# A change to a kernel

A Trainium2 kernel in Tile for eight cores. Each change is traced through the code before it is run; then its result is given, and at the end why.

## The inputs

From the reference program:

~~~python
D_MODEL = 2048
BATCH = 1
SEQ = 256
DEPTH = 1
MLA_HEADS = 8
MLA_Q_RANK = 512
MLA_KV_RANK = 256
MLA_NOPE_DIM = 128
MLA_ROPE_DIM = 64
MLA_V_DIM = 128
MLA_QK_DIM = MLA_NOPE_DIM + MLA_ROPE_DIM
MLA_Q_BLOCK = 128
MOBA_HEADS = 8
MOBA_HEAD_DIM = 128
MOBA_BLOCK = 256
MOBA_TOPK = 3
MOBA_Q_CHUNK = 32
MLA_WIDTH = MLA_HEADS * MLA_V_DIM
MOBA_WIDTH = MOBA_HEADS * MOBA_HEAD_DIM
MIX_WIDTH = MLA_WIDTH + MOBA_WIDTH
IN_SPLITS = (MLA_Q_RANK, MLA_KV_RANK, MLA_ROPE_DIM, MOBA_WIDTH, MOBA_WIDTH, MOBA_WIDTH)
IN_PROJ_DIM = sum(IN_SPLITS)
FFN_DIM = 5632
ROPE_THETA = 10000.0
NORM_EPS = 1e-6
NEG_INF = -1e30
kernel_name = "hymba_mla_moba_macaron_block"
_drawn_inputs = setup_float32
def setup_float32(seed: int = 0) -> dict:
    key = jax.random.key(0)
    ks = jax.random.split(key, 24)
    def w(k, fan_in, fan_out):
        return jax.random.normal(k, (DEPTH, fan_in, fan_out), jnp.float32) * fan_in ** -0.5
    def g(k, n):
        return 1.0 + 0.02 * jax.random.normal(k, (DEPTH, n), jnp.float32)
    return {
        "x": jax.random.normal(ks[0], (BATCH, SEQ, D_MODEL), jnp.float32),
        "ffn1_pre_g": g(ks[1], D_MODEL),
        "ffn1_w_gate": w(ks[2], D_MODEL, FFN_DIM),
        "ffn1_w_up": w(ks[3], D_MODEL, FFN_DIM),
        "ffn1_w_down": w(ks[4], FFN_DIM, D_MODEL),
        "ffn1_post_g": g(ks[5], D_MODEL),
        "mix_pre_g": g(ks[6], D_MODEL),
        "w_in": w(ks[7], D_MODEL, IN_PROJ_DIM),
        "mla_q_norm_g": g(ks[8], MLA_Q_RANK),
        "mla_kv_norm_g": g(ks[9], MLA_KV_RANK),
        "mla_w_uq": w(ks[10], MLA_Q_RANK, MLA_HEADS * MLA_QK_DIM),
        "mla_w_ukv": w(ks[11], MLA_KV_RANK, MLA_HEADS * (MLA_NOPE_DIM + MLA_V_DIM)),
        "mla_out_g": g(ks[12], MLA_WIDTH),
        "moba_out_g": g(ks[13], MOBA_WIDTH),
        "w_out": w(ks[14], MIX_WIDTH, D_MODEL),
        "mix_post_g": g(ks[15], D_MODEL),
        "ffn2_pre_g": g(ks[16], D_MODEL),
        "ffn2_w_gate": w(ks[17], D_MODEL, FFN_DIM),
        "ffn2_w_up": w(ks[18], D_MODEL, FFN_DIM),
        "ffn2_w_down": w(ks[19], FFN_DIM, D_MODEL),
        "ffn2_post_g": g(ks[20], D_MODEL),
    }
def setup_float32(seed=0):
    import zlib
    import numpy as np
    out = dict(_drawn_inputs(seed))
    spreads = {}
    factors = {'ffn1_pre_g': 3.056,
     'ffn1_post_g': 4.423,
     'mla_q_norm_g': 6.387,
     'mla_kv_norm_g': 4.056,
     'mla_out_g': 22.667,
     'moba_out_g': 21.73,
     'mix_post_g': 10.629,
     'ffn2_pre_g': 19.875,
     'ffn2_post_g': 35.069}
    for name, (base, spread) in spreads.items():
        noise = np.random.default_rng([zlib.crc32(name.encode()), seed]).standard_normal(out[name].shape)
        drawn = base * np.exp(spread * noise) if base else spread * noise
        out[name] = __import__('jax').numpy.asarray(drawn.astype(out[name].dtype))
    for name, factor in factors.items():
        out[name] = (out[name] * factor).astype(out[name].dtype)
    return out
def setup_inputs():
    return {k: jnp.asarray(v).astype(jnp.bfloat16) for k, v in setup_float32(0).items()}
~~~

## The kernel

This version passes the check below.

~~~python
import contextlib
import heapq
import numpy as np
import ml_dtypes
from concourse import mybir
import concourse.bass as bass
BF = mybir.dt.bfloat16
F16 = mybir.dt.float16
F32 = mybir.dt.float32
I32 = mybir.dt.int32
AF = mybir.ActivationFunctionType
ALU = mybir.AluOpType
AXC = ("core_a", "core_b", "hbm")
GROUP = [list(range(8))]
EPS = 1e-6
NEG = -1e30
CHUNKS = [(0, 256), (256, 256), (512, 192)]
def input_shard_spec():
    return {
        "ffn1_w_gate": (None, None, AXC),
        "ffn1_w_up": (None, None, AXC),
        "ffn1_w_down": (None, AXC, None),
        "ffn2_w_gate": (None, None, AXC),
        "ffn2_w_up": (None, None, AXC),
        "ffn2_w_down": (None, AXC, None),
        "mla_w_uq": (None, None, AXC),
        "mla_w_ukv": (None, None, AXC),
        "mla_out_g": (None, AXC),
        "moba_out_g": (None, AXC),
        "w_out": (None, None, AXC),
    }
def _consts():
    ident = np.eye(128, dtype=np.float32)
    rot = np.zeros((128, 128), np.float32)
    for m in range(64):
        rot[m + 64, m] = -1.0
        rot[m, m + 64] = 1.0
    kst = np.zeros((128, 128), np.float32)
    for m in range(32):
        kst[m, m] = kst[m + 32, m + 32] = 1.0
        kst[m + 32, m + 64] = -1.0
        kst[m, m + 96] = 1.0
    mask = np.where(np.arange(128)[None, :] <= np.arange(128)[:, None], 0.0, NEG)
    dup = np.kron(np.ones((2, 2)), np.eye(64))
    cb = np.concatenate([ident, rot, kst, mask, dup], axis=1).astype(ml_dtypes.bfloat16)
    def tables(dim):
        inv = (1.0 / (10000.0 ** (np.arange(0, dim, 2, dtype=np.float32) / dim))).astype(np.float32)
        ang = np.arange(256, dtype=np.float32)[None, :] * inv[:, None]
        c = np.concatenate([np.cos(ang), np.cos(ang)], axis=0)
        s = np.concatenate([np.sin(ang), np.sin(ang)], axis=0)
        return c, s
    blk = np.kron(np.eye(16), np.ones((8, 8))) / 4096.0
    m16 = np.kron(np.eye(16), np.ones((8, 1)))
    c1, s1 = tables(128)
    c2, s2 = tables(64)
    cf = np.concatenate([c1, s1, blk, m16, np.concatenate([c2, s2], axis=0)], axis=1)
    return cb, cf.astype(np.float32)
class _Sched:
    def __init__(self):
        self.free = {"P": 0.0, "V": 0.0, "A": 0.0}
        self.ev, self.blocked, self.heap, self.n = {}, {}, [], 0
    def spawn(self, gen, t):
        heapq.heappush(self.heap, (t, self.n, gen))
        self.n += 1
    def signal(self, key, t):
        self.ev[key] = t
        for g, t0 in self.blocked.pop(key, []):
            self.spawn(g, max(t, t0))
    def run(self):
        while self.heap:
            t, _, g = heapq.heappop(self.heap)
            self.now = t
            while True:
                try:
                    k, v, *w = g.send(None)
                except StopIteration:
                    break
                if k == "S":
                    self.signal(v, t)
                    continue
                if k == "E":
                    if v in self.ev:
                        if self.ev[v] <= t:
                            continue
                        t = self.ev[v]
                    else:
                        self.blocked.setdefault(v, []).append((g, t))
                        break
                elif k == "T":
                    t = max(t, v)
                elif k == "X":
                    t += v
                else:
                    s = max(t, self.free[k])
                    self.free[k] = s + v
                    t = s + v + (w[0] if w else 0.13)
                self.spawn(g, t)
                break
        assert not self.blocked, list(self.blocked)
def kernel(tc, ins, outs):
    nc = tc.nc
    cb_np, cf_np = _consts()
    cb_d = nc.inline_tensor(cb_np, "c_bf")
    cf_d = nc.inline_tensor(cf_np, "c_f32")
    pid = nc.sync.partition_id()
    E = mybir.EngineType
    with contextlib.ExitStack() as st:
        wp = st.enter_context(tc.sbuf_pool(name="w", bufs=1))
        ap = st.enter_context(tc.sbuf_pool(name="a", bufs=2))
        pp = st.enter_context(tc.psum_pool(name="ps", bufs=5))
        def big(h, name):
            return pp.tile([128, 512], F32, name=f"{name}_{h}", tag="big", bufs=4)
        def T(h, shape, dt, name, tag, bufs):
            return ap.tile(shape, dt, name=f"{name}_{h}", tag=f"{tag}_{h}", bufs=bufs)
        def misc(h, shape, dt, name):
            return pp.tile(shape, dt, name=f"{name}_{h}", tag=f"misc_{h}", bufs=2)
        chain = []
        def load(out, in_, ahead=6):
            i = nc.sync.dma_start(out=out, in_=in_)
            if len(chain) >= ahead:
                tc.add_manual_dep(
                    i.ins, chain[-ahead].ins.name,
                    mybir.DependencyInfo(mybir.DependencyClass.Sync, mybir.DependencyReason.DATA),
                    reason="dma throttle")
            chain.append(i)
            return i
        S1 = [wp.tile([128, 1040], F32, name=f"S1_{h}") for h in range(2)]
        S2 = [wp.tile([128, 1152], F32, name=f"S2_{h}") for h in range(2)]
        CT = [wp.tile([128, 8, 128], F16, name=f"CT_{h}") for h in range(2)]
        YR = [wp.tile([128, 256], F16, name=f"YR_{h}") for h in range(2)]
        b16 = lambda t: t[:, 0:1024].bitcast(BF)
        h16 = lambda t: t[:, 0:1024].bitcast(F16)
        xin = [b16(S1[h]) for h in range(2)]
        RV = [b16(S1[h]).rearrange("p (r f) -> p r f", r=8) for h in range(2)]
        HT32 = [S1[h][:].rearrange("p (r f) -> p r f", r=8) for h in range(2)]
        HT = [S1[h][:].bitcast(F16).rearrange("p (r f) -> p r f", r=8) for h in range(2)]
        U1 = [h16(S2[h]).rearrange("p (r f) -> p r f", r=8) for h in range(2)]
        U2f = [S2[h][:].rearrange("p (r f) -> p r f", r=8) for h in range(2)]
        U2 = [S2[h][:].bitcast(F16).rearrange("p (t k) -> p t k", k=18) for h in range(2)]
        OG = [b16(S2[h]).rearrange("p (r f) -> p r f", r=8) for h in range(2)]
        cb = wp.tile([128, 640], BF, name="cb")
        ident, rot, kst, mask, dup = (cb[:, i * 128:(i + 1) * 128] for i in range(5))
        grow = wp.tile([24, 128], BF, name="grow")
        nc.scalar.dma_start(out=cb[:, 0:128], in_=cb_d[:, 0:128])
        load(xin[0], ins["x"][0, 0:128, :])
        nc.scalar.dma_start(out=grow[0:16, :], in_=ins["ffn1_pre_g"][0, :].rearrange("(k p) -> k p", p=128))
        nc.scalar.dma_start(out=grow[16:20, :], in_=ins["mla_q_norm_g"][0, :].rearrange("(k p) -> k p", p=128))
        nc.scalar.dma_start(out=grow[20:22, :], in_=ins["mla_kv_norm_g"][0, :].rearrange("(k p) -> k p", p=128))
        nc.scalar.dma_start(out=grow[22:23, :], in_=ins["mla_out_g"][0:1, :])
        nc.scalar.dma_start(out=grow[23:24, :], in_=ins["moba_out_g"][0:1, :])
        def ffn_weights(n):
            gs, us, ds = [], [], []
            for k in range(16):
                gs.append(wp.tile([128, 704], BF, name=f"g{n}_{k}", tag="wgu", bufs=37))
                us.append(wp.tile([128, 704], BF, name=f"u{n}_{k}", tag="wgu", bufs=37))
            for k in range(12):
                ds.append(wp.tile([128, 1024], BF, name=f"d{n}_{k}", tag="wd", bufs=18))
            return gs, us, ds
        W1 = ffn_weights(1)
        W2 = ffn_weights(2)
        def load_gu(n, W, k, ahead=6):
            rows = slice(k * 128, (k + 1) * 128)
            load(W[0][k][:], ins[f"ffn{n}_w_gate"][0, rows, :], ahead)
            load(W[1][k][:], ins[f"ffn{n}_w_up"][0, rows, :], ahead)
        def load_d(n, W, i, ahead=6):
            j, k = divmod(i, 6)
            r = 128 if k < 5 else 64
            if r < 128:
                nc.gpsimd.memset(W[2][i][r:128, :], 0.0)
            load(W[2][i][0:r, :], ins[f"ffn{n}_w_down"][0, k * 128:k * 128 + r, j * 1024:(j + 1) * 1024], ahead)
        for k in range(3):
            load_gu(1, W1, k)
        load(xin[1], ins["x"][0, 128:256, :])
        for k in range(3, 16):
            load_gu(1, W1, k)
        for i in range(12):
            load_d(1, W1, i)
        LATE = 3
        load(cb[:, 128:640], cb_d[:, 128:640], LATE)
        cf = wp.tile([128, 912], F32, name="cf")
        load(cf[:], cf_d[:, :], LATE)
        cosT, sinT, blk, m16, cmT = cf[:, 0:256], cf[:, 256:512], cf[:, 512:640], cf[:, 640:656], cf[:, 656:912]
        xr = []
        for h in range(2):
            t = wp.tile([128, 256], BF, name=f"xr{h}")
            load(t[:], ins["x"][0, bass.ds(pid * 16 + h * 128, 16), :].rearrange("a (q f) -> (a q) f", f=256), LATE)
            xr.append(t)
        gvec = {}
        for nm in ("ffn1_post_g", "mix_pre_g", "mix_post_g", "ffn2_pre_g", "ffn2_post_g"):
            t = wp.tile([128, 256], BF, name="gv_" + nm)
            load(t[:], ins[nm][0, :].rearrange("(q f) -> q f", f=256).unsqueeze(0).to_broadcast([16, 8, 256]), LATE)
            gvec[nm] = t
        w_uq = wp.tile([128, 4, 192], BF, name="w_uq")
        load(w_uq[:], ins["mla_w_uq"][0].rearrange("(k p) f -> p k f", p=128), LATE)
        w_ukv = wp.tile([128, 2, 256], BF, name="w_ukv")
        load(w_ukv[:], ins["mla_w_ukv"][0].rearrange("(k p) f -> p k f", p=128), LATE)
        w_lat = wp.tile([128, 16, 128], BF, name="w_lat")
        w_q = wp.tile([128, 16, 128], BF, name="w_q")
        w_k = wp.tile([128, 16, 128], BF, name="w_k")
        w_v = wp.tile([128, 16, 128], BF, name="w_v")
        for t, base in ((w_lat, 0), (w_q, 832), (w_k, 1856), (w_v, 2880)):
            for i in range(4):
                load(t[:, i * 4:(i + 1) * 4, :], ins["w_in"][0, i * 512:(i + 1) * 512, bass.ds(pid * 128 + base, 128)].rearrange("(k p) f -> p k f", p=128), LATE)
        w_o = wp.tile([128, 16, 256], BF, name="w_o")
        for i in range(4):
            load(w_o[:, i * 4:(i + 1) * 4, :], ins["w_out"][0, i * 512:(i + 1) * 512, :].rearrange("(k p) f -> p k f", p=128), LATE)
        for k in range(16):
            load_gu(2, W2, k, LATE)
        for i in range(12):
            load_d(2, W2, i, LATE)
        st.enter_context(tc.manual_schedule(engines={E.PE, E.Activation, E.DVE, E.Pool}))
        S = _Sched()
        P = lambda d, l=0.15: ("P", d, l)
        V = lambda d, l=0.13: ("V", d, l)
        A = lambda d, l=0.13: ("A", d, l)
        X = lambda d: ("X", d)
        mm = nc.tensor.matmul
        dve = nc.vector
        ident16 = wp.tile([128, 128], F16, name="ident16")
        ones = wp.tile([128, 1], BF, name="ones")
        dve.memset(ones[:], 1.0)
        ones_q = wp.tile([128, 1], BF, name="ones_q")
        dve.memset(ones_q[:], 0.5 / 512)
        ones_kv = wp.tile([128, 1], BF, name="ones_kv")
        dve.memset(ones_kv[:], 0.5 / 256)
        ones_d = wp.tile([128, 1], F32, name="ones_d")
        dve.memset(ones_d[:], 0.5 / 2048)
        epscol = wp.tile([128, 1], F32, name="epscol")
        dve.memset(epscol[:], 256 * EPS)
        onecol = wp.tile([128, 1], F32, name="onecol")
        dve.memset(onecol[:], 256.0)
        us2 = [wp.tile([128, 144], F32, name=f"us2_{h}") for h in range(2)]
        for h in range(2):
            dve.memset(us2[h][:], 0.0)
        hb3 = [wp.tile([128, 256], BF, name=f"hb3_{h}") for h in range(2)]
        for h in range(2):
            dve.memset(hb3[h][:], 0.0)
        gT = wp.tile([128, 24], F32, name="gT")
        w_uqs = wp.tile([128, 4, 256], F16, name="w_uqs")
        w_ukvs = wp.tile([128, 2, 256], F16, name="w_ukvs")
        gh = {nm: wp.tile([128, 256], F32, name="gh_" + nm) for nm in ("ffn1_post_g", "ffn2_post_g", "G2")}
        kT_n = wp.tile([128, 256], F16, name="kT_n")
        kT_p = wp.tile([128, 256], F16, name="kT_p")
        v_a = wp.tile([128, 2, 128], F16, name="v_a")
        kT_m = wp.tile([128, 256], F16, name="kT_m")
        v_m = wp.tile([128, 2, 128], F16, name="v_m")
        X1 = [wp.tile([128, 256], F32, name=f"x1_{h}") for h in range(2)]
        X2 = [wp.tile([128, 256], F32, name=f"x2_{h}") for h in range(2)]
        X1G = [wp.tile([128, 256], F32, name=f"x1g_{h}") for h in range(2)]
        SC = [wp.tile([128, 2], F32, name=f"sc_{h}") for h in range(2)]
        part = [wp.tile([128, 2048], BF, name=f"part_{h}") for h in range(2)]
        hTt = [wp.tile([128, 6, 128], BF, name=f"hT_{h}") for h in range(2)]
        R2 = [wp.tile([128, 2], F32, name=f"r2_{h}") for h in range(2)]
        def rsqrt2x(h, pairs):
            tmp = [T(h, [128, 1], F32, "nwt", "nwt", 4) for _ in pairs]
            for y, xh in pairs:
                dve.tensor_scalar(y.bitcast(I32), xh.bitcast(I32), -0.5, float(0x5F3759DF - 0x400000), ALU.mult, ALU.add)
            for _ in range(2):
                for (y, xh), a in zip(pairs, tmp):
                    dve.tensor_scalar(a[:], y, y, xh, ALU.mult, ALU.mult)
                for (y, xh), a in zip(pairs, tmp):
                    dve.tensor_scalar(y, a[:], 1.5, y, ALU.subtract, ALU.mult)
            return V(0.95 if len(pairs) == 1 else 1.1)
        cc_box = []
        def send(h, key, out, in_, lat, **kw):
            cc, sems = cc_box
            sem = sems[key]
            inc = cc.remote_dma_broadcast_einops(out, in_, remote_sem=sem, **kw)
            cc.wait_inc(sem, inc, acquire=[out])
            return X(lat)
        def gu_mm(ps, lhs, W, c, k):
            c0, cw = CHUNKS[c]
            mm(ps[:, 0:cw], lhsT=lhs, rhs=W[0][k][:, c0:c0 + cw], start=(k == 0), stop=False)
            mm(ps[:, 256:256 + cw], lhsT=lhs, rhs=W[1][k][:, c0:c0 + cw], start=False, stop=(k == 15))
            return P(2 * cw / 1950, 0.0)
        def silu(h, n, c, ps, r=None):
            c0, cw = CHUNKS[c]
            th = T(h, [128, 256], F32, "th", "th", 2)
            if r is not None:
                yield ("E", ("r2", h))
            nc.scalar.activation(th[:, 0:cw], ps[:, 0:cw], AF.Tanh, scale=0.5 if r is None else r[:, 0:1])
            yield A(0.27)
            dve.scalar_tensor_tensor(th[:, 0:cw], th[:, 0:cw], 1.0, ps[:, 0:cw], ALU.add, ALU.mult)
            yield V(0.4, 0.0)
            hb = hb3[h] if c == 2 else T(h, [128, 256], BF, "hb", "hb", 2)
            dve.scalar_tensor_tensor(hb[:, 0:cw], th[:, 0:cw], 0.5 if r is None else r[:, 1:2], ps[:, 256:256 + cw], ALU.mult, ALU.mult)
            yield V(0.4)
            tp = misc(h, [128, 256], BF, "tp")
            nc.tensor.transpose(tp[:, 0:128], hb[:, 0:128], ident)
            nc.tensor.transpose(tp[:, 128:256], hb[:, 128:256], ident)
            yield P(0.14)
            nc.scalar.copy(hTt[h][:, 2 * c:2 * c + 2, :], tp[:].rearrange("p (k t) -> p k t", t=128))
            yield A(0.27)
            yield ("S", ("hT", n, h, c))
        def dn_evac(h, n, j, ps):
            if j % 2 == 0:
                nc.scalar.copy(part[h][:, j * 512:(j + 1) * 512], ps[:])
                yield A(0.48)
            else:
                dve.tensor_copy(part[h][:, j * 512:(j + 1) * 512], ps[:])
                yield V(0.6)
            yield ("S", ("dn", n, h, j))
        def gu(h, n, c, lhs, W, r=None, arr=None):
            ps = big(h, "gu")
            for k in range(16):
                if arr:
                    yield ("T", arr(k))
                yield gu_mm(ps, lhs(k), W, c, k)
            S.spawn(silu(h, n, c, ps, r), S.now + 0.3)
        def dn(h, n, W, arr=None):
            for c in range(3):
                yield ("E", ("hT", n, h, c))
            for j in range(4):
                ps = big(h, "dn")
                for k in range(6):
                    if arr:
                        yield ("T", arr(j // 2 * 6 + k))
                    mm(ps[:], lhsT=hTt[h][:, k, :], rhs=W[2][j // 2 * 6 + k][:, j % 2 * 512:(j % 2 + 1) * 512], start=(k == 0), stop=(k == 5))
                    yield P(0.263, 0.0)
                S.spawn(dn_evac(h, n, j, ps), S.now + 0.42)
        xT = [h16(S2[h]).rearrange("p (k t) -> p k t", k=16) for h in range(2)]
        def consts():
            yield ("T", 12.4)
            dve.tensor_copy(ident16[:], ident)
            yield V(0.2)
            yield ("T", 13.2)
            gps = misc(0, [128, 24], BF, "gps")
            nc.tensor.transpose(gps[:], grow[:], ident[0:24, 0:24])
            yield P(0.1)
            dve.tensor_copy(gT[:], gps[:])
            yield V(0.1)
            yield ("S", "gT")
        def prep(h, t0):
            yield ("T", t0)
            x = xin[h]
            ss = T(h, [128, 2], F32, "ss1", "ss1", 1)
            nc.scalar.activation(part[h][:, 0:1024], x[:, 0:1024], AF.Square, accum_out=ss[:, 0:1])
            dve.scalar_tensor_tensor(part[h][:, 1024:2048], x[:, 1024:2048], 1.0, x[:, 1024:2048], ALU.mult, ALU.mult, accum_out=ss[:, 1:2])
            yield V(1.1)
            ms = T(h, [128, 1], F32, "ms", "ms", 2)
            dve.tensor_scalar(ms[:], ss[:, 0:1], ss[:, 1:2], 0.5 / 2048, ALU.add, ALU.mult)
            yield V(0.1)
            dve.tensor_scalar(ms[:], ms[:], EPS / 2, None, ALU.add)
            yield V(0.1)
            rr = T(h, [128, 1], F32, "ms", "ms", 2)
            yield rsqrt2x(h, [(rr[:], ms[:])])
            yield ("E", "gT")
            dg = T(h, [128, 128], F16, "dg", "dg", 1)
            dve.tensor_scalar(dg[:], ident16[:], rr[:], None, ALU.mult)
            yield V(0.15)
            for i in range(4):
                tp = misc(h, [128, 4, 128], F32, "xtp")
                for k in range(4):
                    kk = i * 4 + k
                    mm(tp[:, k, :], lhsT=x[:, kk * 128:(kk + 1) * 128], rhs=dg[:], start=True, stop=True)
                yield P(0.35)
                if i % 2 == 0:
                    dve.tensor_tensor(xT[h][:, i * 4:(i + 1) * 4, :], tp[:], gT[:, i * 4:(i + 1) * 4].unsqueeze(2).to_broadcast([128, 4, 128]), ALU.mult)
                    yield V(0.6)
                else:
                    for k in range(4):
                        kk = i * 4 + k
                        nc.scalar.activation(xT[h][:, kk, :], tp[:, k, :], AF.Copy, scale=gT[:, kk:kk + 1])
                    yield A(0.85)
                yield ("S", ("x", h, i))
            yield ("S", ("prep", h))
        def arr_gu1(k):
            return 14.8 + 1.09 * k + (1.6 if k >= 3 else 0)
        def arr_dn1(i):
            return 32.8 + 0.8 * (i + 1)
        def ffn1():
            lhs = [lambda k: xT[0][:, k, :], lambda k: xT[1][:, k, :]]
            ps = [big(0, "gu"), big(0, "gu"), big(0, "gu"), big(1, "gu")]
            LAG = 5
            for k in range(16 + LAG):
                if k < 16:
                    yield ("E", ("x", 0, k // 4))
                    yield ("T", arr_gu1(k))
                    for c in range(3):
                        yield gu_mm(ps[c], lhs[0](k), W1, c, k)
                    if k == 15:
                        for c in range(3):
                            S.spawn(silu(0, 1, c, ps[c]), S.now + 0.3)
                if k >= LAG:
                    yield ("E", ("x", 1, (k - LAG) // 4))
                    yield gu_mm(ps[3], lhs[1](k - LAG), W1, 0, k - LAG)
            S.spawn(silu(1, 1, 0, ps[3]), S.now + 0.3)
            yield from gu(1, 1, 1, lhs[1], W1)
            yield from dn(0, 1, W1, arr_dn1)
            yield from gu(1, 1, 2, lhs[1], W1)
            yield from dn(1, 1, W1)
        def late_consts():
            yield ("E", "open")
            yield ("T", 48.0)
            for i, (o, a, b) in enumerate((("ffn1_post_g", "ffn1_post_g", None), ("ffn2_post_g", "ffn2_post_g", None), ("G2", "mix_post_g", "ffn2_pre_g"))):
                if b is None:
                    nc.gpsimd.tensor_scalar(gh[o][:], gvec[a][:], 0.5, None, ALU.mult)
                else:
                    nc.gpsimd.tensor_tensor(gh[o][:], gvec[a][:], gvec[b][:], ALU.mult)
            for h in range(2):
                j = T(h, [128, 256], F32, "junk", "junk", 2)
                ss = T(h, [128, 1], F32, "ss", "ss", 2)
                nc.scalar.activation(j[:], xr[h][:], AF.Square, accum_out=ss[:])
                yield A(0.4)
                ps = misc(h, [128, 1], F32, "ssp")
                mm(ps[:], lhsT=blk, rhs=onecol[:], start=True, stop=False)
                mm(ps[:], lhsT=blk, rhs=ss[:], start=False, stop=True)
                yield P(0.1)
                yield rsqrt2x(h, [(SC[h][:, 0:1], ps[:])])
                dve.tensor_scalar(SC[h][:, 1:2], SC[h][:, 0:1], SC[h][:, 0:1], 256 * EPS, ALU.mult, ALU.mult)
                yield V(0.1)
            yield ("T", 50.5)
            for i in range(4):
                dve.tensor_scalar(w_uqs[:, i, 0:192], w_uq[:, i, :], gT[:, 16 + i:17 + i], None, ALU.mult)
                yield V(0.18, 0.0)
            dve.tensor_scalar(w_uqs[:, :, 192:224], w_uqs[:, :, 160:192], -1.0, None, ALU.mult)
            dve.tensor_copy(w_uqs[:, :, 224:256], w_uqs[:, :, 128:160])
            yield V(0.2, 0.0)
            for i in range(2):
                dve.tensor_scalar(w_ukvs[:, i, :], w_ukv[:, i, :], gT[:, 20 + i:21 + i], None, ALU.mult)
                yield V(0.2, 0.0)
        def stats(h, src):
            ps = misc(h, [128, 1], F32, "ssp")
            mm(ps[:], lhsT=blk, rhs=epscol[:], start=True, stop=False)
            j = T(h, [128, 256], F32, "junk", "junk", 2)
            ss = T(h, [128, 1], F32, "ss", "ss", 2)
            nc.scalar.activation(j[:], src, AF.Square, accum_out=ss[:])
            yield A(0.4)
            mm(ps[:], lhsT=blk, rhs=ss[:], start=False, stop=True)
            yield P(0.1)
            r = T(h, [128, 1], F32, "rr", "rr", 2)
            yield rsqrt2x(h, [(r[:], ps[:])])
            return r
        def reduce_parts(h, n):
            yield ("E", ("dn", n, h, 2))
            yield ("E", ("dn", n, h, 3))
            yield send(h, f"rv{n}{h}", RV[h], part[h][:], 2.6, rearrange="R (S a) (q f) -> S (a q) R f", sizes=dict(q=8))
            ps = misc(h, [128, 256], F32, "rs")
            for r in range(8):
                mm(ps[:], lhsT=ident, rhs=RV[h][:, r, :], start=(r == 0), stop=(r == 7))
            yield P(1.2)
            return ps
        def shard_to_cols(h, u, us):
            tp = misc(h, [128, 256], F16, "utp")
            for j in range(2):
                nc.tensor.transpose(tp[:, j * 128:(j + 1) * 128], u[:, j * 128:(j + 1) * 128], ident16[:])
            yield P(0.15)
            dve.tensor_copy(us.rearrange("p a (q j) -> p j a q", j=2), tp[:].rearrange("p (j a q) -> p j a q", j=2, q=8))
            yield V(0.35)
        def middle(h):
            rs = yield from reduce_parts(h, 1)
            hg = T(h, [128, 256], F32, "hg", "hg", 2)
            g = stats(h, rs[:])
            yield next(g)
            dve.tensor_tensor(hg[:], rs[:], gh["ffn1_post_g"][:], ALU.mult)
            r = yield from g
            x1 = X1[h]
            dve.scalar_tensor_tensor(x1[:], hg[:], r[:], xr[h][:], ALU.mult, ALU.add)
            yield V(0.4)
            g = stats(h, x1[:])
            yield next(g)
            xg = T(h, [128, 256], F32, "hg", "hg", 2)
            dve.tensor_tensor(xg[:], x1[:], gvec["mix_pre_g"][:], ALU.mult)
            r = yield from g
            u = T(h, [128, 256], F16, "u", "u", 1)
            dve.tensor_scalar(u[:], xg[:], r[:], None, ALU.mult)
            yield V(0.25)
            us = T(h, [128, 256], F16, "us", "us", 1)
            yield from shard_to_cols(h, u[:], us[:].rearrange("p (a k) -> p a k", k=16))
            yield send(h, f"U1{h}", U1[h], us[:], 2.5, repeat="R p f -> S p R f")
            S.spawn(moba(h), S.now + 1.2)
            dve.scalar_tensor_tensor(X1G[h][:], x1[:], SC[h][:, 0:1], gvec["ffn2_pre_g"][:], ALU.mult, ALU.mult)
            yield from mla(h)
            yield from project(h)
            yield from second_norm(h)
        def u1(h):
            Uk = U1[h].rearrange("p r (a k) -> p (r a) k", k=16)
            return lambda k: Uk[:, :, k]
        send32 = [wp.tile([128, 130], F32, name=f"send_{h}") for h in range(2)]
        def softmax_pv(h, ps, scale, v, col, gcol, tg):
            nk = 128 * (h + 1)
            snd = send32[h][:].bitcast(F16)
            mx = T(h, [128, 1], F32, "mx", "mx" + tg, 1)
            dve.reduce_max(mx[:], ps[:, 0:nk], axis=mybir.AxisListType.X)
            yield V(0.2 + 0.13 * h)
            nm = T(h, [128, 1], F32, "nm", "nm" + tg, 1)
            dve.tensor_scalar(nm[:], mx[:], scale, -1.0, ALU.mult, ALU.mult)
            yield V(0.07)
            p = T(h, [128, 256], F16, "p", "p" + tg, 1)
            rs = T(h, [128, 1], F32, "rs", "rs" + tg, 1)
            nc.scalar.activation(p[:, 0:nk], ps[:, 0:nk], AF.Exp, bias=nm[:], scale=scale, accum_out=rs[:])
            yield A(0.3 + 0.13 * h)
            ri = T(h, [128, 1], F32, "ri", "ri" + tg, 1)
            dve.reciprocal(ri[:], rs[:])
            yield V(0.07)
            dgi = T(h, [128, 128], F16, "dgi", "dgi" + tg, 1)
            dve.tensor_scalar(dgi[:], ident16[:], ri[:], None, ALU.mult)
            yield V(0.15)
            tp = misc(h, [128, 256], F32, "ptp")
            for b in range(h + 1):
                mm(tp[:, b * 128:(b + 1) * 128], lhsT=p[:, b * 128:(b + 1) * 128], rhs=dgi[:], start=True, stop=True)
            yield P(0.07 * (h + 1))
            pT = T(h, [128, 256], F16, "pT", "pT" + tg, 1)
            dve.tensor_copy(pT[:, 0:nk], tp[:, 0:nk])
            yield V(0.2 + 0.13 * h)
            o = misc(h, [128, 128], F32, "o")
            for b in range(h + 1):
                mm(o[:], lhsT=v[:, b, :], rhs=pT[:, b * 128:(b + 1) * 128], start=(b == 0), stop=(b == h))
            yield P(0.07 * (h + 1))
            sq = T(h, [128, 128], BF, "sq", "sq" + tg, 1)
            nc.scalar.activation(sq[:], o[:], AF.Square)
            dve.tensor_scalar(snd[:, col * 128:(col + 1) * 128], o[:], gT[:, gcol:gcol + 1], None, ALU.mult)
            yield V(0.2)
            s2 = misc(h, [128, 1], F32, "s2")
            mm(s2[:], lhsT=sq[:], rhs=ones[:], start=True, stop=True)
            yield P(0.07)
            dve.tensor_copy(send32[h][:, 128 + col:129 + col], s2[:])
            yield V(0.07)
            yield ("S", ("head", h, col))
        def moba(h):
            ts = slice(h * 128, (h + 1) * 128)
            u = u1(h)
            yield ("E", ("lat", h))
            qk = big(h, "qk")
            for i, w in enumerate((w_q, w_k)):
                for k in range(16):
                    mm(qk[:, i * 128:(i + 1) * 128], lhsT=w[:, k, :], rhs=u(k), start=(k == 0), stop=(k == 15))
                    if k % 4 == 3:
                        yield P(0.28, 0.0)
            yield X(0.15)
            qb = T(h, [128, 256], F16, "qb", "qb", 1)
            nc.scalar.copy(qb[:], qk[:, 0:256])
            yield A(0.27)
            mm(qk[:, 256:512], lhsT=rot, rhs=qb[:], start=True, stop=True)
            yield P(0.13)
            t1 = T(h, [128, 2, 128], F16, "t1", "t1", 1)
            t2 = T(h, [128, 2, 128], F16, "t2", "t2", 1)
            dve.tensor_tensor(t1[:], qk[:, 0:256].rearrange("p (i t) -> p i t", i=2), cosT[:, ts].unsqueeze(1).to_broadcast([128, 2, 128]), ALU.mult)
            yield V(0.35, 0.0)
            dve.tensor_tensor(t2[:], qk[:, 256:512].rearrange("p (i t) -> p i t", i=2), sinT[:, ts].unsqueeze(1).to_broadcast([128, 2, 128]), ALU.mult)
            yield V(0.35)
            dve.tensor_tensor(kT_m[:, ts], t1[:, 1, :], t2[:, 1, :], ALU.add)
            yield V(0.15)
            vp = misc(h, [128, 128], F32, "vp")
            for k in range(16):
                mm(vp[:], lhsT=u(k), rhs=w_v[:, k, :], start=(k == 0), stop=(k == 15))
                if k % 4 == 3:
                    yield P(0.28, 0.0)
            yield X(0.15)
            nc.scalar.copy(v_m[:, h, :], vp[:])
            yield A(0.2)
            sm = big(h, "sm")
            if h:
                for i, t in enumerate((t1, t2)):
                    mm(sm[:, 0:128], lhsT=t[:, 0, :], rhs=kT_m[:, 0:128], start=(i == 0), stop=(i == 1))
            for i, t in enumerate((t1, t2)):
                mm(sm[:, ts], lhsT=t[:, 0, :], rhs=kT_m[:, ts], start=(i == 0), stop=False)
            mm(sm[:, ts], lhsT=ident, rhs=mask, start=False, stop=True)
            yield P(0.25 + 0.14 * h)
            yield from softmax_pv(h, sm, 128 ** -0.5, v_m, 1, 23, "m")
        def mla(h):
            ts = slice(h * 128, (h + 1) * 128)
            u = u1(h)
            lp = misc(h, [128, 128], F32, "lp")
            for k in range(16):
                mm(lp[:], lhsT=w_lat[:, k, :], rhs=u(k), start=(k == 0), stop=(k == 15))
            yield P(1.15)
            yield ("S", ("lat", h))
            ls = T(h, [128, 128], F16, "ls", "ls", 1)
            nc.scalar.copy(ls[:], lp[:])
            yield A(0.2)
            C = CT[h]
            yield send(h, f"CT{h}", C[:], ls[:], 2.1, repeat="R p f -> S p R f")
            sq = T(h, [128, 6, 128], BF, "csq", "csq", 1)
            nc.scalar.activation(sq[:, 4:6, :], C[:, 4:6, :], AF.Square)
            nc.scalar.activation(sq[:, 0:4, :], C[:, 0:4, :], AF.Square)
            pr = big(h, "pr")
            kp, qp = pr[:, 0:256], pr[:, 256:384]
            for i in range(2):
                mm(kp, lhsT=C[:, 4 + i, :], rhs=w_ukvs[:, i, :], start=(i == 0), stop=(i == 1))
            yield P(0.26)
            st_ = misc(h, [128, 2], F32, "st")
            for i in range(2):
                mm(st_[:, 0:1], lhsT=sq[:, 4 + i, :], rhs=ones_kv[:], start=(i == 0), stop=(i == 1))
            kr = T(h, [128, 128], F16, "kr", "kr", 1)
            nc.scalar.copy(kr[:], kp[:, 0:128])
            yield P(0.1)
            pe = big(h, "pe")
            for i in range(4):
                mm(pe[:, 0:128], lhsT=w_uqs[:, i, 128:256], rhs=C[:, i, :], start=(i == 0), stop=(i == 3))
            mm(pe[:, 128:256], lhsT=kst, rhs=C[:, 6, :], start=True, stop=True)
            for i in range(4):
                mm(qp, lhsT=w_uqs[:, i, 0:128], rhs=C[:, i, :], start=(i == 0), stop=(i == 3))
            for i in range(4):
                mm(st_[:, 1:2], lhsT=sq[:, i, :], rhs=ones_q[:], start=(i == 0), stop=(i == 3))
            xh = T(h, [128, 2], F32, "xh", "xh", 1)
            rb = T(h, [128, 2], F32, "rb", "rb", 1)
            dve.tensor_scalar(xh[:, 0:1], st_[:, 0:1], EPS / 2, None, ALU.add)
            yield rsqrt2x(h, [(rb[:, 0:1], xh[:, 0:1])])
            dgk = T(h, [128, 128], F16, "dgk", "dgk", 1)
            dve.tensor_scalar(dgk[:], ident16[:], rb[:, 0:1], None, ALU.mult)
            yield V(0.15)
            mm(pe[:, 256:384], lhsT=kr[:], rhs=dgk[:], start=True, stop=True)
            tq = T(h, [128, 2, 128], F16, "tq", "tq", 1)
            dve.tensor_tensor(tq[:], pe[:, 0:256].rearrange("p (i t) -> p i t", i=2), cmT[:, ts].unsqueeze(1).to_broadcast([128, 2, 128]), ALU.mult)
            qn = T(h, [128, 128], F16, "qn", "qn", 1)
            nc.scalar.copy(qn[:], qp)
            yield V(0.35)
            mm(pe[:, 384:512], lhsT=dup, rhs=tq[:, 1, :], start=True, stop=True)
            nc.scalar.copy(kT_n[:, ts], pe[:, 256:384])
            yield P(0.07)
            nc.scalar.copy(kT_p[:, ts], pe[:, 384:512])
            nc.scalar.activation(v_a[:, h, :], kp[:, 128:256], AF.Copy, scale=rb[:, 0:1])
            yield A(0.2)
            sa = big(h, "sa")
            if h:
                mm(sa[:, 0:128], lhsT=qn[:], rhs=kT_n[:, 0:128], start=True, stop=False)
                mm(sa[:, 0:128], lhsT=tq[:, 0, :], rhs=kT_p[:, 0:128], start=False, stop=True)
            mm(sa[:, ts], lhsT=ident, rhs=mask, start=True, stop=False)
            mm(sa[:, ts], lhsT=qn[:], rhs=kT_n[:, ts], start=False, stop=False)
            mm(sa[:, ts], lhsT=tq[:, 0, :], rhs=kT_p[:, ts], start=False, stop=True)
            dve.tensor_scalar(xh[:, 1:2], st_[:, 1:2], EPS / 2, None, ALU.add)
            yield rsqrt2x(h, [(rb[:, 1:2], xh[:, 1:2])])
            sc = T(h, [128, 1], F32, "sc", "scq", 1)
            dve.tensor_scalar(sc[:], rb[:, 1:2], 192 ** -0.5, None, ALU.mult)
            yield V(0.07)
            yield from softmax_pv(h, sa, sc[:], v_a, 0, 22, "a")
        def project(h):
            yield ("E", ("head", h, 0))
            yield ("E", ("head", h, 1))
            yield send(h, f"HT{h}", HT32[h], send32[h][:], 2.5, repeat="R p f -> S p R f")
            yp = big(h, "yp")
            for r in range(8):
                mm(yp[:, 256:512], lhsT=HT[h][:, r, 128:256], rhs=w_o[:, 8 + r, :], start=(r == 0), stop=(r == 7))
            rr = T(h, [128, 2], F32, "rr2", "rr2", 1)
            dve.reduce_sum(rr[:], HT32[h][:, :, 128:130].rearrange("p r c -> p c r"), axis=mybir.AxisListType.X)
            rh = T(h, [128, 2], F32, "rh", "rh", 1)
            dve.tensor_scalar(rh[:], rr[:], 0.5 / 1024, EPS / 2, ALU.mult, ALU.add)
            rsqrt2x(h, [(rr[:, i:i + 1], rh[:, i:i + 1]) for i in (1, 0)])
            yield P(1.1)
            for r in range(8):
                mm(yp[:, 0:256], lhsT=HT[h][:, r, 0:128], rhs=w_o[:, r, :], start=(r == 0), stop=(r == 7))
            yield P(0.6, 0.0)
            yt = T(h, [128, 256], F32, "yt", "hg", 2)
            nc.scalar.activation(yt[:], yp[:, 256:512], AF.Copy, scale=rr[:, 1:2])
            yield P(0.5)
            y = T(h, [128, 256], F16, "y", "u", 1)
            dve.scalar_tensor_tensor(y[:], yp[:, 0:256], rr[:, 0:1], yt[:], ALU.mult, ALU.add)
            yield V(0.4)
            yield send(h, f"YR{h}", YR[h][:], y[:], 2.1, rearrange="R (S a) f -> S (a R) f")
        def second_norm(h):
            yr = YR[h]
            yg = T(h, [128, 256], F32, "yg", "hg", 2)
            ygs = T(h, [128, 256], F32, "ygs", "hg", 2)
            g = stats(h, yr[:])
            yield next(g)
            dve.scalar_tensor_tensor(ygs[:], yr[:], SC[h][:, 0:1], gh["G2"][:], ALU.mult, ALU.mult)
            nc.gpsimd.tensor_tensor(yg[:], yr[:], gvec["mix_post_g"][:], ALU.mult)
            r = yield from g
            u = T(h, [128, 256], F16, "u", "u", 1)
            dve.scalar_tensor_tensor(u[:], ygs[:], r[:], X1G[h][:], ALU.mult, ALU.add)
            yield V(0.4, 0.0)
            dve.scalar_tensor_tensor(X2[h][:], yg[:], r[:], X1[h][:], ALU.mult, ALU.add)
            us = us2[h]
            j = T(h, [128, 256], F32, "junk", "junk", 2)
            ss = T(h, [128, 1], F32, "ss", "ss", 2)
            nc.scalar.activation(j[:], X2[h][:], AF.Square, scale=SC[h][:, 0:1], accum_out=ss[:])
            yield from shard_to_cols(h, u[:], us[:].bitcast(F16).rearrange("p (a k) -> p a k", k=18)[:, :, 0:16])
            dve.tensor_scalar(us[:, 8:9], ss[:], SC[h][:, 1:2], None, ALU.add)
            yield V(0.15)
            yield send(h, f"U2{h}", U2f[h], us[:], 2.5, repeat="R p f -> S p R f")
            yield ("S", ("U2", h))
            M = T(h, [128, 8, 16], F32, "M", "M", 1)
            dve.tensor_tensor(M[:], U2f[h][:, :, 8].unsqueeze(2).to_broadcast([128, 8, 16]), m16.unsqueeze(1).to_broadcast([128, 8, 16]), ALU.mult)
            yield V(0.3)
            yield X(0.4)
            ps = misc(h, [128, 1], F32, "r2p")
            mm(ps[:], lhsT=M[:].rearrange("p r a -> p (r a)"), rhs=ones_d[:], start=True, stop=True)
            yield P(0.1)
            r = T(h, [128, 1], F32, "rr", "rr", 2)
            yield rsqrt2x(h, [(r[:], ps[:])])
            dve.tensor_scalar(R2[h][:, 0:1], r[:], 0.5, None, ALU.mult)
            dve.tensor_scalar(R2[h][:, 1:2], r[:], r[:], 0.5, ALU.mult, ALU.mult)
            yield V(0.2)
            yield ("S", ("r2", h))
        def u2(h):
            return lambda k: U2[h][:, :, k]
        def ffn2():
            yield ("E", ("U2", 0))
            for c in range(3):
                yield from gu(0, 2, c, u2(0), W2, R2[0])
            yield ("E", ("U2", 1))
            yield from gu(1, 2, 0, u2(1), W2, R2[1])
            yield from dn(0, 2, W2)
            yield from gu(1, 2, 1, u2(1), W2, R2[1])
            yield from gu(1, 2, 2, u2(1), W2, R2[1])
            yield from dn(1, 2, W2)
        def final(h):
            rs = yield from reduce_parts(h, 2)
            hg = T(h, [128, 256], F32, "hg", "hg", 2)
            g = stats(h, rs[:])
            yield next(g)
            dve.tensor_tensor(hg[:], rs[:], gh["ffn2_post_g"][:], ALU.mult)
            r = yield from g
            o = T(h, [128, 256], BF, "xo", "us", 1)
            dve.scalar_tensor_tensor(o[:], hg[:], r[:], X2[h][:], ALU.mult, ALU.add)
            yield V(0.4)
            yield send(h, f"OG{h}", OG[h], o[:], 2.5, repeat="R p f -> S p R f")
            nc.sync.dma_start(
                out=outs[0][0, h * 128:(h + 1) * 128, :].rearrange("(r a) (q f) -> (a q) r f", a=16, f=256),
                in_=OG[h])
        KEYS = [k + str(h) for h in range(2) for k in ("rv1", "U1", "CT", "HT", "YR", "U2", "rv2", "OG")]
        def opener():
            yield ("E", ("prep", 0))
            yield ("E", ("prep", 1))
            cc = st.enter_context(tc.collective(
                replica_groups=GROUP, sems=len(KEYS),
                shared_outs=[t[:] for t in (*S1, *S2, *CT, *YR)]))
            cc_box[:] = [cc, dict(zip(KEYS, cc.sems))]
            yield ("S", "open")
        for gen in (consts(), prep(0, 12.2), prep(1, 18.6), ffn1(), opener(), late_consts(),
                    middle(0), middle(1), ffn2(), final(0), final(1)):
            S.spawn(gen, 0.0)
        S.run()
~~~

## The check

Each version is built for the chip and then run in the instruction-level simulator with its race detector on. The run must end, and the outputs must be finite and agree with the reference within bounds. A version can fail by a data race, a semaphore race, a deadlock, NaN or inf, wrong values, a read of memory that it has not written, or a refusal by the build. The simulator fills memory that was never written with NaN and refuses most reads of bytes that still belong to an earlier tile. Tile gives a tile its slot at its first write; tiles of one tag take their slots in the order in which the code first writes them, while other ready work may be reordered; a deadlock over slots is found when the kernel is built.

## Change 1, to the kernel above

~~~diff
--- before.py
+++ after.py
@@ -105,6 +105,7 @@
     pid = nc.sync.partition_id()
     E = mybir.EngineType
     with contextlib.ExitStack() as st:
+        st.enter_context(tc.manual_schedule(engines={E.PE, E.Activation, E.DVE, E.Pool, E.SP}))
         wp = st.enter_context(tc.sbuf_pool(name="w", bufs=1))
         ap = st.enter_context(tc.sbuf_pool(name="a", bufs=2))
         pp = st.enter_context(tc.psum_pool(name="ps", bufs=5))
@@ -154,8 +155,11 @@
                 gs.append(wp.tile([128, 704], BF, name=f"g{n}_{k}", tag="wgu", bufs=37))
                 us.append(wp.tile([128, 704], BF, name=f"u{n}_{k}", tag="wgu", bufs=37))
             for k in range(12):
-                ds.append(wp.tile([128, 1024], BF, name=f"d{n}_{k}", tag="wd", bufs=18))
+                ds.append(dz[k // 6] if k % 6 == 5 else wp.tile([128, 1024], BF, name=f"d{n}_{k}", tag="wd", bufs=16))
             return gs, us, ds
+        dz = [wp.tile([128, 1024], BF, name=f"dz{i}") for i in range(2)]
+        for t in dz:
+            nc.gpsimd.memset(t[64:128, :], 0.0)
         W1 = ffn_weights(1)
         W2 = ffn_weights(2)
         def load_gu(n, W, k, ahead=6):
@@ -165,8 +169,6 @@
         def load_d(n, W, i, ahead=6):
             j, k = divmod(i, 6)
             r = 128 if k < 5 else 64
-            if r < 128:
-                nc.gpsimd.memset(W[2][i][r:128, :], 0.0)
             load(W[2][i][0:r, :], ins[f"ffn{n}_w_down"][0, k * 128:k * 128 + r, j * 1024:(j + 1) * 1024], ahead)
         for k in range(3):
             load_gu(1, W1, k)
@@ -175,25 +177,25 @@
             load_gu(1, W1, k)
         for i in range(12):
             load_d(1, W1, i)
-        LATE = 3
-        load(cb[:, 128:640], cb_d[:, 128:640], LATE)
+        LATE, SMALL = 4, 8
+        load(cb[:, 128:640], cb_d[:, 128:640], SMALL)
         cf = wp.tile([128, 912], F32, name="cf")
-        load(cf[:], cf_d[:, :], LATE)
+        load(cf[:], cf_d[:, :], SMALL)
         cosT, sinT, blk, m16, cmT = cf[:, 0:256], cf[:, 256:512], cf[:, 512:640], cf[:, 640:656], cf[:, 656:912]
         xr = []
         for h in range(2):
             t = wp.tile([128, 256], BF, name=f"xr{h}")
-            load(t[:], ins["x"][0, bass.ds(pid * 16 + h * 128, 16), :].rearrange("a (q f) -> (a q) f", f=256), LATE)
+            load(t[:], ins["x"][0, bass.ds(pid * 16 + h * 128, 16), :].rearrange("a (q f) -> (a q) f", f=256), SMALL)
             xr.append(t)
         gvec = {}
         for nm in ("ffn1_post_g", "mix_pre_g", "mix_post_g", "ffn2_pre_g", "ffn2_post_g"):
             t = wp.tile([128, 256], BF, name="gv_" + nm)
-            load(t[:], ins[nm][0, :].rearrange("(q f) -> q f", f=256).unsqueeze(0).to_broadcast([16, 8, 256]), LATE)
+            load(t[:], ins[nm][0, :].rearrange("(q f) -> q f", f=256).unsqueeze(0).to_broadcast([16, 8, 256]), SMALL)
             gvec[nm] = t
         w_uq = wp.tile([128, 4, 192], BF, name="w_uq")
-        load(w_uq[:], ins["mla_w_uq"][0].rearrange("(k p) f -> p k f", p=128), LATE)
+        load(w_uq[:], ins["mla_w_uq"][0].rearrange("(k p) f -> p k f", p=128), SMALL)
         w_ukv = wp.tile([128, 2, 256], BF, name="w_ukv")
-        load(w_ukv[:], ins["mla_w_ukv"][0].rearrange("(k p) f -> p k f", p=128), LATE)
+        load(w_ukv[:], ins["mla_w_ukv"][0].rearrange("(k p) f -> p k f", p=128), SMALL)
         w_lat = wp.tile([128, 16, 128], BF, name="w_lat")
         w_q = wp.tile([128, 16, 128], BF, name="w_q")
         w_k = wp.tile([128, 16, 128], BF, name="w_k")
@@ -207,8 +209,8 @@
         for k in range(16):
             load_gu(2, W2, k, LATE)
         for i in range(12):
-            load_d(2, W2, i, LATE)
-        st.enter_context(tc.manual_schedule(engines={E.PE, E.Activation, E.DVE, E.Pool}))
+            if i % 6 < 5:
+                load_d(2, W2, i, LATE)
         S = _Sched()
         P = lambda d, l=0.15: ("P", d, l)
         V = lambda d, l=0.13: ("V", d, l)
@@ -257,10 +259,10 @@
                 dve.tensor_scalar(y.bitcast(I32), xh.bitcast(I32), -0.5, float(0x5F3759DF - 0x400000), ALU.mult, ALU.add)
             for _ in range(2):
                 for (y, xh), a in zip(pairs, tmp):
-                    dve.tensor_scalar(a[:], y, y, xh, ALU.mult, ALU.mult)
+                    dve.scalar_tensor_tensor(a[:], y, xh, y, ALU.mult, ALU.mult)
                 for (y, xh), a in zip(pairs, tmp):
-                    dve.tensor_scalar(y, a[:], 1.5, y, ALU.subtract, ALU.mult)
-            return V(0.95 if len(pairs) == 1 else 1.1)
+                    dve.scalar_tensor_tensor(y, a[:], 1.5, y, ALU.subtract, ALU.mult)
+            return V(1.05)
         cc_box = []
         def send(h, key, out, in_, lat, **kw):
             cc, sems = cc_box
@@ -318,7 +320,7 @@
                     mm(ps[:], lhsT=hTt[h][:, k, :], rhs=W[2][j // 2 * 6 + k][:, j % 2 * 512:(j % 2 + 1) * 512], start=(k == 0), stop=(k == 5))
                     yield P(0.263, 0.0)
                 S.spawn(dn_evac(h, n, j, ps), S.now + 0.42)
-        xT = [h16(S2[h]).rearrange("p (k t) -> p k t", k=16) for h in range(2)]
+        xT = [part[h][:].bitcast(F16).rearrange("p (k t) -> p k t", k=16) for h in range(2)]
         def consts():
             yield ("T", 12.4)
             dve.tensor_copy(ident16[:], ident)
@@ -334,8 +336,8 @@
             yield ("T", t0)
             x = xin[h]
             ss = T(h, [128, 2], F32, "ss1", "ss1", 1)
-            nc.scalar.activation(part[h][:, 0:1024], x[:, 0:1024], AF.Square, accum_out=ss[:, 0:1])
-            dve.scalar_tensor_tensor(part[h][:, 1024:2048], x[:, 1024:2048], 1.0, x[:, 1024:2048], ALU.mult, ALU.mult, accum_out=ss[:, 1:2])
+            nc.scalar.activation(b16(S2[h])[:, 0:1024], x[:, 0:1024], AF.Square, accum_out=ss[:, 0:1])
+            dve.scalar_tensor_tensor(b16(S2[h])[:, 1024:2048], x[:, 1024:2048], 1.0, x[:, 1024:2048], ALU.mult, ALU.mult, accum_out=ss[:, 1:2])
             yield V(1.1)
             ms = T(h, [128, 1], F32, "ms", "ms", 2)
             dve.tensor_scalar(ms[:], ss[:, 0:1], ss[:, 1:2], 0.5 / 2048, ALU.add, ALU.mult)
@@ -389,14 +391,16 @@
             yield from dn(0, 1, W1, arr_dn1)
             yield from gu(1, 1, 2, lhs[1], W1)
             yield from dn(1, 1, W1)
+            for i in (5, 11):
+                load_d(2, W2, i, LATE)
         def late_consts():
             yield ("E", "open")
             yield ("T", 48.0)
-            for i, (o, a, b) in enumerate((("ffn1_post_g", "ffn1_post_g", None), ("ffn2_post_g", "ffn2_post_g", None), ("G2", "mix_post_g", "ffn2_pre_g"))):
-                if b is None:
-                    nc.gpsimd.tensor_scalar(gh[o][:], gvec[a][:], 0.5, None, ALU.mult)
-                else:
-                    nc.gpsimd.tensor_tensor(gh[o][:], gvec[a][:], gvec[b][:], ALU.mult)
+            for nm in ("ffn1_post_g", "ffn2_post_g"):
+                dve.tensor_scalar(gh[nm][:], gvec[nm][:], 0.5, None, ALU.mult)
+                yield V(0.2)
+            dve.tensor_tensor(gh["G2"][:], gvec["mix_post_g"][:], gvec["ffn2_pre_g"][:], ALU.mult)
+            yield V(0.3)
             for h in range(2):
                 j = T(h, [128, 256], F32, "junk", "junk", 2)
                 ss = T(h, [128, 1], F32, "ss", "ss", 2)
@@ -535,10 +539,10 @@
             yield P(0.13)
             t1 = T(h, [128, 2, 128], F16, "t1", "t1", 1)
             t2 = T(h, [128, 2, 128], F16, "t2", "t2", 1)
-            dve.tensor_tensor(t1[:], qk[:, 0:256].rearrange("p (i t) -> p i t", i=2), cosT[:, ts].unsqueeze(1).to_broadcast([128, 2, 128]), ALU.mult)
-            yield V(0.35, 0.0)
+            nc.gpsimd.tensor_tensor(t1[:], qb[:].rearrange("p (i t) -> p i t", i=2), cosT[:, ts].unsqueeze(1).to_broadcast([128, 2, 128]), ALU.mult)
             dve.tensor_tensor(t2[:], qk[:, 256:512].rearrange("p (i t) -> p i t", i=2), sinT[:, ts].unsqueeze(1).to_broadcast([128, 2, 128]), ALU.mult)
             yield V(0.35)
+            yield X(0.4)
             dve.tensor_tensor(kT_m[:, ts], t1[:, 1, :], t2[:, 1, :], ALU.add)
             yield V(0.15)
             vp = misc(h, [128, 128], F32, "vp")
~~~

### Trace

1. Hunks in order.
   - `tc.manual_schedule` moves ahead of the pools and gains `E.SP`.
   - Tag `wd` drops from 18 to 16 slots. Two tiles `dz` serve as d5 and d11 of both FFNs, with rows 64:128 zeroed once on Pool; the memset leaves `load_d`.
   - Throttle distances become 4 and 8.
   - W2's d5 and d11 loads move from the up-front loop to the end of `ffn1`.
   - The Newton steps use `scalar_tensor_tensor`.
   - `xT` moves from S2 to `part`; the square scratch moves from `part` to S2.
   - The `gh` products move from Pool to DVE, with yields.
   - `t1` is computed on Pool from `qb` instead of on DVE from `qk`.

2. Can SP in program order block for ever? Its stream is x, 32 W1 gate/up loads (x[1] after k=2), 12 d loads, the constants, `w_in`, `w_o`, 32 W2 gate/up loads, 10 W2 d loads, later the two `dz` loads, then OG. `wgu` has 37 slots: W1 takes 32, and g2_0, u2_0, g2_1, u2_1, g2_2 take the free five. u2_2 waits for a W1 tile whose last reader is `gu(1, 1, 2, ...)`. Before that, PE needs W1, x, `cb`, `cf` and the received parts, all loaded ahead of u2_2 on SP. The wait can be met.

3. `wd`: W1 uses d0-4 and d6-10, ten slots; W2 uses ten more, twenty over 16. The first six W2 tiles are free; the last four wait for W1 tiles read last by `dn(1, 1, W1)`. That needs `hT` of half 1 and W1's d tiles, none queued on SP behind the waiting loads. The engine behind `remote_dma_broadcast_einops` is not printed. If it were SP, the sends would sit behind these loads while PE's half-0 reduction sits before `dn(1, 1)`. That cannot be decided here and counts only as a residual risk.

4. Does `dz` hold the right bytes? `dz` is bound before `ffn_weights(1)` is called, so the closure resolves. W[2][5] is dz[0] and W[2][11] is dz[1] for n=1 and n=2. `load_d` with k=5 has r=64 and writes `[0:64]`; the memset covers `[64:128]`, and no later writer touches it. All 128 rows are defined for both FFNs.

5. Is the second load of `dz` emitted between the right readers? It follows `yield from dn(1, 1, W1)`, so all W1 reads of dz (halves 0 and 1) are emitted first and the write waits on them. FFN2's `dn(0, 2, W2)` needs `("U2", 0)` and hT of three chunks. U2 of half 0 comes after the chain of RV, U1, CT, HT, YR and U2 sends, more than 20 µs of model time after `dn(0, 1)`; `dn(1, 1)` ends about 10 µs after it. FFN2's reads are thus emitted after the load and depend on it.

6. Space: `wd` loses two tiles of 1024 bf16, 4096 B per partition; `dz` adds the same 4096 B. The sum is unchanged.

7. `xT` in `part`: 2048 bf16 recast as 2048 fp16 is 16×128, so the shape fits. Is it overwritten early? part[0] is next written by `dn_evac(0, 1, ...)`, after the chunk matmuls on xT[0]. part[1] is read until `gu(1, 1, 2)` and written by the evacuation of `dn(1, 1)`, which comes later. Both orders are tile dependencies on one tile.

8. S2 scratch: ACT writes elements 0:1024 and DVE 1024:2048 of the bf16 view, inside the first 4096 B of 4608. Could a peer's U1 write collide? `opener` waits for both `prep` signals, and the S2 writes precede them. After the change no local op reads or writes S2 until U1 lands, whereas xT formerly stayed there. S1 is still read as `x` only inside `prep`. Closed by `shared_outs` being opened after `("prep", 0)` and `("prep", 1)`.

9. Newton: first step (y·xh)·y, formerly (y·y)·xh; second step (a−1.5)·y as before. Two rounds flip the sign twice, so y stays positive. In `stats`, `xh` is PSUM `[128,1]`, but it is the pointer scalar; both tensor inputs are SBUF starting at partition 0. The Trainium skill's limit of one PSUM tensor input on VectorE does not count pointer scalars. Writing `y` over in1 is element by element on width 1. No problem.

10. `gh` timing. At 48.0 `ffn1_post_g` is emitted, `ffn2_post_g` near 48.33, `G2` near 48.66. First reader: `middle(0)`. `dn(0, 1)` starts near 40.8 and ends near 47.3, evacuation near 48.4, RV at 51.0, the sum near 52.4, `hg` after 52.5. The writers precede it in emission. `G2` is first read in `second_norm`, far later.

11. The yields push the rest of `late_consts` by about 1.1 µs. The half-0 `ssp` matmul moves from about 48.5 to near 50, still before `rs` of half 0 near 51. `misc_0` has two slots: late `ssp`, `rs`, then stats' `ssp` makes three. Does PE stall for ever at the stats matmul? The late `ssp` is released by a DVE read that needs only matmuls already queued. `rs` is released by the ACT square and DVE `hg`, neither of which needs the stats matmul. Whichever slot is reused, it comes free.

12. Are SC and the scaled weights still early enough? SC[0] lands near 51 and SC[1] near 53; the weights finish near 54.5. X1G reads SC[0] after the U1 send, near 58; `w_ukvs` is read after the CT send, past 62. Both hold with room.

13. `t1` on Pool: inputs `qb` (SBUF fp16) and `cosT` (SBUF fp32), output SBUF fp16, so the rule that GpSimd cannot touch PSUM is respected. `qb` is written by `nc.scalar.copy` before it. DVE's `kT_m` add and the PE reads of `t1` are cross-engine and tracked. Values: `qb` is fp16 of `qk`, already the source of the rotated half, and `t1` was stored as fp16 anyway; the extra rounding is about 2^-11. Pool emission follows a dependency order, so `t1` waits on nothing emitted later.

14. `big` with four slots: `pr` and `pe` have all readers emitted before `sa`, and `qk` before `sm`. One half therefore holds at most three tiles with pending accesses; half 1's attention trails by about 10 µs. Shifts of a few tenths do not fill all four with unfinished PE work.

15. Throttle 4 and 8 only index `chain` backwards to earlier loads on the same queue, which SP here issues in program order, so they add no cycle to the order checked in step 2. The manual context now closes after the pools; the lines deciding whether that is allowed are not printed.

16. Forecast: no race, missing write or illegal operand was found. The riskiest new access is the reload of `dz` by SP, closed by its emission after `yield from dn(1, 1, W1)` and before any FFN2 read. The remaining doubt is deadlock through the fixed SP order if unseen collective instructions use SP. A pass is the likelier result.

Verdict before the run: it passes the check (chance of passing: 77 in 100).

### Result

The version passed the check.

## Why change 1 passed

A near version deadlocked:

~~~text
concourse.bass_interp.DeadlockException: Deadlock detected!
Tile u2_2_173 (needed by I-306, InstDMACopy from kernel.py::119) is waiting for a slot of tag 'wgu' of pool 'w' (bufs=37); all of that tag's slots are held by g1_0_126, g1_10_146, g1_11_148, g1_12_150, g1_13_152, g1_14_154, g1_15_156, g1_1_128, g1_2_130, g1_3_132, g1_4_134, g1_5_136, g1_6_138, g1_7_140, g1_8_142, g1_9_144, g2_0_168, g2_1_170, g2_2_172, u1_0_127, u1_10_147, u1_11_149, u1_12_151, u1_13_153, u1_14_155, u1_15_157, u1_1_129, u1_2_131, u1_3_133, u1_4_135, u1_5_137, u1_6_139, u1_7_141, u1_8_143, u1_9_145, u2_0_169, u2_1_171.
[cut]
~~~

From that version to this one:

~~~diff
--- before.py
+++ after.py
@@ -106,4 +106,5 @@
     E = mybir.EngineType
     with contextlib.ExitStack() as st:
+        st.enter_context(tc.manual_schedule(engines={E.PE, E.Activation, E.DVE, E.Pool, E.SP}))
         wp = st.enter_context(tc.sbuf_pool(name="w", bufs=1))
         ap = st.enter_context(tc.sbuf_pool(name="a", bufs=2))
@@ -209,6 +210,6 @@
             load_gu(2, W2, k, LATE)
         for i in range(12):
-            load_d(2, W2, i, LATE)
-        st.enter_context(tc.manual_schedule(engines={E.PE, E.Activation, E.DVE, E.Pool}))
+            if i % 6 < 5:
+                load_d(2, W2, i, LATE)
         S = _Sched()
         P = lambda d, l=0.15: ("P", d, l)
@@ -391,4 +392,6 @@
             yield from gu(1, 1, 2, lhs[1], W1)
             yield from dn(1, 1, W1)
+            for i in (5, 11):
+                load_d(2, W2, i, LATE)
         def late_consts():
             yield ("E", "open")
~~~

The place most easily broken is the sharing of `dz`. `W[2][5]` and `W[2][11]` are the same two tiles for both FFNs, so a reload placed before FFN1's reads in the traced order makes those reads wait for it. Here `if i % 6 < 5:` skips the early reload, and `for i in (5, 11):` issues it after `yield from dn(1, 1, W1)`. FFN1 therefore depends only on its own load, and the reload waits for FFN1's matmuls.

The near version reloads `dz` in the up-front loop, so `dn(0, 1, W1, arr_dn1)` at k=5 needs FFN2's d5. With `LATE` at 4, each load waits for the fourth load before it. Counted from g2_0 as 0, d5 is 37 and u2_2 is 5, exactly eight steps of 4 apart, so d5 waits for u2_2.

The message shows u2_2 waiting on `wgu`: 32 W1 tiles and g2_0, u2_0, g2_1, u2_1, g2_2 fill all 37 slots. Every W1 gate and up tile is still read by `gu(1, 1, 2, ...)`, which PE issues after `dn(0, 1, ...)`. That closes the cycle. The message, as far as it is printed, names only the slot wait; the `dz` link and the throttle steps are read from the code. The diff also puts SP under `tc.manual_schedule` from the start, but that hunk alone would leave `dn(0, 1, ...)` dependent on the early reload. The build finds the cycle, so no program reaches a chip.

The trace in hindsight. The forecast was right. Step 5 decided it: the reload follows `dn(1, 1, W1)` in the traced order, with step 2 showing that the `wgu` wait can be met. No step that decides the verdict is false. Step 2 has wrong details: it lists the received parts among what is "all loaded ahead of u2_2 on SP", but no `load` brings them; they arrive by the peers' sends, as step 3 treats them; and `cb[:, 0:128]` is loaded by `nc.scalar.dma_start`. Neither step says that an early reload would deadlock; step 16 does single out the reload as the riskiest access and closes it with the correct line.

Step 3 left open which engine carries the sends, and step 15 the closing of the schedule context; both rested on lines not printed. The pass settles that neither stops this version in the build or simulator. Steps 10 to 12 and 14, and in step 5 the placing of FFN2's reads after the reload, rest on times from the kernel's own scheduling model, not on a run.

To carry over. When one tile is made to serve two phases of weights, check that its reload is issued after the first phase's last read. Otherwise those reads wait for the reload, and any slot wait ahead of it can close a cycle.
